# A change to a kernel

A Trainium2 kernel in Tile. Each change is traced through the code before it is run; then its result is given, and at the end why.

## The inputs

From the reference program:

~~~python
D_MODEL = 1024
BATCH = 1
SEQ = 512
DEPTH = 2
HEAD_DIM = 64
ROPE_THETA = 10000.0
NORM_EPS = 1e-6
NEG = -1e30
BRANCH_W = D_MODEL // 2
N_BRANCH = 4
NSA_HEADS = BRANCH_W // HEAD_DIM
NSA_KV = 2
NSA_R = NSA_HEADS // NSA_KV
CMP_LEN = 32
CMP_STRIDE = 16
CMP_HIDDEN = 256
SEL_LEN = 64
SEL_TOPK = 16
NSA_WINDOW = 512
SEL_Q_CHUNK = 32
FORCE_BONUS = 1e3
SWA_HEADS = BRANCH_W // HEAD_DIM
SWA_KV = 2
SWA_R = SWA_HEADS // SWA_KV
SWA_WINDOW = 128
Q_BLOCK = 128
CONV_CH = BRANCH_W
CONV_WIDTH = 31
POOL_CH = BRANCH_W
POOL_WINDOWS = (2, 4, 8, 16)
POOL_GROUPS = 4
POOL_GROUP_CH = POOL_CH // POOL_GROUPS
D_FF = ((8 * D_MODEL // 3) + 127) // 128 * 128
FFN_CONV_WIDTH = 3
IN_SIZES = (
    NSA_HEADS * HEAD_DIM,
    3 * 2 * NSA_KV * HEAD_DIM,
    3 * NSA_HEADS,
    SWA_HEADS * HEAD_DIM,
    2 * SWA_KV * HEAD_DIM,
    2 * CONV_CH,
    POOL_CH,
)
IN_COLS = sum(IN_SIZES)
kernel_name = "hybrid_nsa_conformer_pool_swa_block"
_drawn_inputs = setup_inputs
def setup_inputs(seed: int = 0) -> dict:
    key = jax.random.key(seed)
    ks = jax.random.split(key, 24)
    f32 = jnp.float32
    L = DEPTH
    def nrm(k, shape, scale):
        return jax.random.normal(k, shape, f32) * scale
    return {
        "x": nrm(ks[0], (BATCH, SEQ, D_MODEL), 1.0),
        "norm_mix_pre": 1.0 + nrm(ks[1], (L, D_MODEL), 0.05),
        "norm_mix_post": 1.0 + nrm(ks[2], (L, D_MODEL), 0.05),
        "norm_ffn_pre": 1.0 + nrm(ks[3], (L, D_MODEL), 0.05),
        "norm_ffn_post": 1.0 + nrm(ks[4], (L, D_MODEL), 0.05),
        "w_in": nrm(ks[5], (L, D_MODEL, IN_COLS), D_MODEL ** -0.5),
        "nsa_cmp_pos": nrm(ks[6], (L, 2, CMP_LEN, HEAD_DIM), 0.1),
        "nsa_cmp_w1": nrm(ks[7], (L, 2, CMP_LEN * HEAD_DIM, CMP_HIDDEN), (CMP_LEN * HEAD_DIM) ** -0.5),
        "nsa_cmp_w2": nrm(ks[8], (L, 2, CMP_HIDDEN, HEAD_DIM), CMP_HIDDEN ** -0.5),
        "swa_sinks": nrm(ks[9], (L, SWA_HEADS), 0.5),
        "conv_w": nrm(ks[10], (L, CONV_WIDTH, CONV_CH), CONV_WIDTH ** -0.5),
        "conv_b": nrm(ks[11], (L, CONV_CH), 0.01),
        "conv_ln_g": 1.0 + nrm(ks[12], (L, CONV_CH), 0.05),
        "conv_ln_b": nrm(ks[13], (L, CONV_CH), 0.01),
        "pool_w": nrm(ks[14], (L, POOL_GROUPS, POOL_GROUP_CH, POOL_GROUP_CH), POOL_GROUP_CH ** -0.5),
        "pool_scale": 1.0 + nrm(ks[15], (L, POOL_CH), 0.1),
        "w_branch": nrm(ks[16], (L, N_BRANCH, BRANCH_W, D_MODEL), BRANCH_W ** -0.5),
        "w_gate": nrm(ks[17], (L, D_MODEL, N_BRANCH * D_MODEL), D_MODEL ** -0.5),
        "w_o": nrm(ks[18], (L, D_MODEL, D_MODEL), D_MODEL ** -0.5),
        "ffn_w_up": nrm(ks[19], (L, D_MODEL, 2 * D_FF), D_MODEL ** -0.5),
        "ffn_conv_w": nrm(ks[20], (L, FFN_CONV_WIDTH, 2 * D_FF), FFN_CONV_WIDTH ** -0.5),
        "ffn_conv_b": nrm(ks[21], (L, 2 * D_FF), 0.01),
        "ffn_w_down": nrm(ks[22], (L, D_FF, D_MODEL), D_FF ** -0.5),
    }
def setup_inputs(seed=0):
    import zlib
    import numpy as np
    out = dict(_drawn_inputs(seed))
    spreads = {}
    factors = {'swa_sinks': 7.055, 'conv_b': 4.637, 'conv_ln_b': 8.0, 'ffn_conv_b': 4.932}
    for name, (base, spread) in spreads.items():
        noise = np.random.default_rng([zlib.crc32(name.encode()), seed]).standard_normal(out[name].shape)
        drawn = base * np.exp(spread * noise) if base else spread * noise
        out[name] = jnp.asarray(drawn.astype(out[name].dtype))
    for name, factor in factors.items():
        out[name] = (out[name] * factor).astype(out[name].dtype)
    return out
~~~

## The kernel

This version passes the check below. Parts that the changes do not touch are left out, as marked.

~~~python
from collections import deque
from contextlib import ExitStack
import numpy as np
import concourse.bass as bass
import concourse.tile as tile
from concourse import mybir
F32 = mybir.dt.float32
F32R = mybir.dt.float32r
AF = mybir.ActivationFunctionType
ALU = mybir.AluOpType
AX = mybir.AxisListType
PSUM = bass.MemoryType.PSUM
DRAM = bass.MemoryType.DRAM
L = 2
D = 1024
S = 512
DFF = 2816
NP_ = DFF // 128
EPS = 1e-6
BIG = 1e30
C_GELU = 0.7978845608028654
O_AKV = 512
O_AG = 1280
O_DQ = 1304
O_DKV = 1816
O_B = 2072
O_C = 3096
WMAX = 1024
def place(k):
    if k[0] == "fs":
        return (16, 32, 32, 16)[k[2]]
    return 16 if k[0] in ("up", "pw", "wo", "dn") else 0
def unit_width(k):
    if k[0] == "fs":
        return (1024, 1024, 0, 0)[k[2]]
    return {"vt": 816, "w2": 640, "pw": 512, "up": 512}.get(k[0], 1024)
P_CW, P_CB, P_LG, P_LB, P_PS, P_FW, P_FB, P_POS, P_SK = 0, 124, 128, 132, 136, 140, 272, 316, 348
NPRM = 356
C_COS, C_SIN, C_CM, C_DM, C_CMP, C_RM, C_PT, C_BD, C_ID = 0, 512, 1024, 1536, 1792, 1920, 1924, 1988, 1992
NCST = 2120
NG = 60
NRAW = 5
NSPL = 4
MANUAL = {mybir.EngineType.SP, mybir.EngineType.Pool}
LT = 3
SCA = 2
SCD = 3
F_C = 2.5
F_T = 2.8
F_V = 1.6
Y_X = 2.0
Y_G = 6.0
Y_R = 3.0
Y_K = 6.0
T_R = 1.0
T_K = 3.0
T_A = 5.5
T_Q = 3.0
T_C = 5.0
W_LO = 0.22
SLACK = 0.9
SLACK0 = 0.6
SLACK2 = 1.5
MAXB = 1.5
SEVEN = set(range(5, NP_ - 1))
EVERY = 13.5
FROM = 80.0
H_2 = 1.0
H_T = 3.0
class Null:
    def __getattr__(self, n):
        return self
    def __call__(self, *a, **k):
        return self
    def __getitem__(self, i):
        return self
    def __enter__(self):
        return self
    def __exit__(self, *a):
        return False
def build(tc, x, wts, prm, gains, cst, out, order=None):
    nc = tc.nc
    recording = order is None
    order = [] if recording else order
    V, A, G, T, SP = nc.vector, nc.scalar, nc.gpsimd, nc.tensor, nc.sync
    with ExitStack() as ctx:
        pool = lambda name, bufs, **k: ctx.enter_context(tc.tile_pool(name=name, bufs=bufs, **k))
        pc = pool("cst", 1)
        pw = pool("w", 1)
        pm = pool("m", 1)
        pg = pool("g", 1)
        ps_ = pool("ps", 1, space=PSUM)
        pd = pool("dr", 1, space=DRAM)
        ctx.enter_context(tc.manual_schedule(engines=MANUAL))
        uid = [0]
        def nm(s):
            uid[0] += 1
            return f"{s}{uid[0]}"
        def slot(w=512, dt=F32, name="g"):
            return pg.tile([128, w], dt, tag="g", bufs=NG, name=nm(name))
        def small(w=8, name="sm"):
            return pg.tile([128, w], F32, tag="sm", bufs=32, name=nm(name))
        def bank(name="ps"):
            return ps_.tile([128, 512], F32, tag="ps", bufs=8, name=nm(name))
        def f(t):
            return t.bitcast(F32)
        def dram(src, offset, ap):
            return src if recording else bass.AP(tensor=src.tensor, offset=src.offset + offset, ap=ap)
        offs = []
        o = 0
        for _, k in order:
            offs.append(o)
            o += 128 * unit_width(k)
        pos = {"dma": 0, "spl": 0, "use": 0}
        raw, parts = {}, {}
        def w_early(i):
            if recording:
                return
            raw[i] = [slot(name="br") for _ in range(2)]
            for h in range(2):
                SP.dma_start(raw[i][h], dram(wts, offs[i] + h * 512, [[1024, 128], [1, 512]]))
        def w_dma():
            while pos["dma"] < len(order) and sum(not isinstance(r, list) for r in raw.values()) < NRAW:
                i = pos["dma"]
                w = unit_width(order[i][1])
                key = order[i][1]
                blk = lambda j, c: dram(wts, offs[j] + c, [[1024, 128], [1, 512]])
                if key[0] == "fs" and key[2]:
                    t = sums[order[i][0], key[1]]
                    if key[2] == 3:
                        raw[i] = [slot(name="rs")]
                        SP.dma_start(raw[i][0], t[:, 1536:2048])
                    else:
                        raw[i] = pw.tile([128, WMAX], F32, tag="raw", bufs=NRAW, name=nm("raw"))
                        if key[2] == 1:
                            SP.dma_start(raw[i], t[:, 0:1024])
                        else:
                            SP.dma_start(raw[i][:, 0:512], t[:, 1024:1536])
                            SP.dma_start(raw[i][:, 512:1024], blk(order.index((order[i][0], ("fs", key[1], 1))), 512))
                elif i not in raw and w:
                    raw[i] = pw.tile([128, WMAX], F32, tag="raw", bufs=NRAW, name=nm("raw"))
                    SP.dma_start(raw[i][:, :w], dram(wts, offs[i], [[w, 128], [1, w]]))
                pos["dma"] += 1
        sums, presum = {}, deque()
        def sum_up(l):
            if recording:
                return
            steps = {}
            for i, (ll, key) in enumerate(order):
                if ll != l or key[0] != "fs" or key[2]:
                    continue
                n = len([k for k in sums if k[0] == l])
                t = sums[l, key[1]] = pd.tile([128, 2048], F32, name=nm("sum"))
                b = lambda j, c, w=512: dram(wts, offs[j] + c, [[1024, 128], [1, w]])
                s2, s1, s3, s4 = (t[:, c:c + 512] for c in (0, 512, 1024, 1536))
                def copies(i=i, t=t, b=b, s1=s1, s2=s2):
                    SP.dma_start(s1, b(i + 1, 0))
                    SP.dma_start(s2, b(i, 0))
                    SP.dma_start(t[:, 1024:2048], b(i, 0, 1024))
                def one(i=i, b=b, s1=s1, s3=s3):
                    G.dma_start(s1, b(i + 1, 512), accum_op=ALU.add)
                    G.dma_start(s3, b(i + 1, 0), accum_op=ALU.add)
                def two(s1=s1, s2=s2):
                    G.dma_start(s2, s1, accum_op=ALU.add)
                def three(s2=s2, s4=s4):
                    G.dma_start(s4, s2, accum_op=ALU.add)
# ... lines 167 to 171 left out
        def presums(us):
            credit_p[0] += us
            while presum and credit_p[0] >= EVERY:
                credit_p[0] -= EVERY
                for fn in presum.popleft():
                    fn()
        def split_tiles(i):
            ts = [pw.tile([128, WMAX + 128], F32R, tag=t, bufs=NSPL, name=nm(t)) for t in ("whi", "wlo")]
            return [t[:, place(order[i][1]):] for t in ts]
        def halves(i, *srcs):
            hi, lo = split_tiles(i)
            c = 0
            for s, n in srcs:
                A.activation(hi[:, c:c + n], s, AF.Copy)
                V.tensor_tensor(lo[:, c:c + n], s, f(hi[:, c:c + n]), op=ALU.subtract)
                c += n
            parts[i] = (hi, lo)
        def w_seven(i):
            r = raw.pop(i)
            halves(i, (r[0], 512) if isinstance(r, list) else (r, 1024))
        def w_split(q, roomy=False):
            if recording:
                return
            while pos["spl"] <= min(q, len(order) - 1):
                i = pos["spl"]
                w_dma()
                w = unit_width(order[i][1])
                if order[i][1][0] == "fs":
                    w_seven(i)
                    pos["spl"] += 1
                    w_dma()
                    continue
                r = raw.pop(i)
                if roomy:
                    hs, ls = [], []
                    for c in range(0, w, 512):
                        n = min(512, w - c)
                        hi, lo = slot(dt=F32R, name="bh"), slot(dt=F32R, name="bl")
                        src = r[c // 512] if isinstance(r, list) else r[:, c:c + n]
                        A.activation(hi[:, :n], src, AF.Copy)
                        V.tensor_tensor(lo[:, :n], src, f(hi[:, :n]), op=ALU.subtract)
                        hs.append(hi)
                        ls.append(lo)
                    parts[i] = (hs, ls)
                else:
                    hi, lo = split_tiles(i)
                    for c, s in ((0, r[0]), (512, r[1])) if isinstance(r, list) else ((0, r[:, :w]),):
                        n = 512 if isinstance(r, list) else w
                        A.activation(hi[:, c:c + n], s, AF.Copy)
                        V.tensor_tensor(lo[:, c:c + n], s, f(hi[:, c:c + n]), op=ALU.subtract)
                    parts[i] = (hi, lo)
                pos["spl"] += 1
                w_dma()
        def w_ahead(n=NSPL - 1):
            w_split(pos["use"] - 1 + n)
        def w_get(l, key):
            if recording:
                order.append((l, key))
                return nc, nc
            assert order[pos["use"]] == (l, key), (order[pos["use"]], key)
            w_split(pos["use"])
            p = parts.pop(pos["use"])
            pos["use"] += 1
            return p
        def wc(w, c, n=128):
            if isinstance(w, list):
                return w[c // 512][:, c % 512:c % 512 + n]
            return w[:, c:c + n]
        bg = deque()
        clk = {"pe": 0.0, "dve": 0.0, "slack": SLACK}
        def pe(us):
            clk["pe"] += us
        def dve(us):
            clk["dve"] = max(clk["dve"], clk["pe"]) + us
        def behind():
            return clk["dve"] - clk["pe"]
        due = []
        def later(us, fn):
            due.append([us, fn])
            due.sort(key=lambda e: e[0])
        def flush():
            while due:
                due.pop(0)[1]()
        def pump(us):
            for e in due:
                e[0] -= us
            while due and due[0][0] <= 0.0:
                due.pop(0)[1]()
            pe(us)
            presums(us)
            dve(W_LO * us)
            while bg and behind() < clk["slack"]:
                bg.popleft()()
        MM = 0.2133
        def mm(o, lhsT, rhs, start, stop, **kw):
            T.matmul(o, lhsT=lhsT, rhs=rhs, start=start, stop=stop, **kw)
        def t_group(ps, l, key, hi, lo):
            w, wl = w_get(l, key)
            n = len(hi)
            for kt in range(n):
# ... lines 272 to 275 left out
                if kt == n // 2:
                    w_ahead()
                if kt % 2 == 1:
                    pump(6 * MM)
                    yield 6 * MM
        def proj(ps, l, key):
            return t_group(ps, l, key, [hT_hi[:, k, :] for k in range(8)], [hT_lo[:, k, :] for k in range(8)])
        def run(g):
            for _ in g:
                pass
        def hilo(src, scale=1.0, name="hl"):
            dve(0.62)
            hi = slot(dt=F32R, name=name + "h")
            lo = slot(dt=F32R, name=name + "l")
            if scale == 1.0:
                A.activation(hi, src, AF.Copy)
                V.tensor_tensor(lo, src, f(hi), op=ALU.subtract)
            else:
                A.activation(hi, src, AF.Copy, scale=scale)
                V.scalar_tensor_tensor(lo, src, scale, f(hi), op0=ALU.mult, op1=ALU.subtract)
            return hi, lo
        def load_gain(l, j):
            r = []
            for h in range(2):
                g = slot(name="gain")
                SP.dma_start(g, dram(gains, (l * 4 + j) * D + h * 512, [[0, 128], [1, 512]]))
                r.append(g)
            return r
        def load_x(src, t):
            hs = []
            for h in range(2):
                s = slot(name="xr")
                SP.dma_start(s, src[t * 128:(t + 1) * 128, h * 512:(h + 1) * 512])
                hs.append(s)
            return hs
        def rstd(a0, a1):
            v = small()
            V.tensor_scalar(v[:, 0:1], a0, EPS, a1, op0=ALU.add, op1=ALU.add)
            G.tensor_tensor(v[:, 1:2], v[:, 0:1], mhalf[:, 0:1], op=ALU.pow)
            return v[:, 1:2]
        def sumsq(src):
            j = slot(name="junk")
            a = small()
            A.activation(j, src, AF.Square, scale=1.0 / 32.0, accum_out=a[:, 0:1])
            return a[:, 0:1]
        class PreNorm:
            def __init__(self, gain):
                self.gain, self.sq, self.r, self.y = gain, {}, {}, {}
            def square(self, t, xs):
                self.sq[t] = (xs, [sumsq(xs[h]) for h in range(2)])
            def root(self, t):
                self.r[t] = rstd(*self.sq[t][1])
            def scale(self, t):
                xs = self.sq.pop(t)[0]
                self.y[t] = []
                for h in range(2):
                    o = slot(name="yn")
                    V.scalar_tensor_tensor(o, xs[h], self.r[t], self.gain[h], op0=ALU.mult, op1=ALU.mult)
                    self.y[t].append(o)
            def turn(self, *ts):
                bs = {}
                for t in ts:
                    y = self.y.pop(t)
                    for h in range(2):
                        bs[t, h] = bank("tr")
                        for k in range(4):
                            T.transpose(bs[t, h][:, k * 128:k * 128 + 128], y[h][:, k * 128:k * 128 + 128], ident)
                        bv = bs[t, h].rearrange("p (k t) -> p k t", k=4)
                        A.activation(hT_hi[:, h * 4:h * 4 + 4, t * 128:t * 128 + 128], bv, AF.Copy)
                for h in range(2):
                    for t in ts:
                        r = slice(h * 4, h * 4 + 4), slice(t * 128, t * 128 + 128)
                        bv = bs[t, h].rearrange("p (k t) -> p k t", k=4)
                        V.tensor_tensor(hT_lo[:, r[0], r[1]], bv, f(hT_hi[:, r[0], r[1]]), op=ALU.subtract)
        region = ExitStack()
        ffn_order = ExitStack()
        def in_order(*engines):
            region.enter_context(tc.manual_schedule(engines=set(engines)))
        E_A, E_V, E_T = mybir.EngineType.Activation, mybir.EngineType.DVE, mybir.EngineType.PE
        def head(l, keys, hooks):
            ws = [w_get(l, k) for k in keys]
            banks = [bank("hd") for _ in keys]
            for p in range(2):
                q = slice(p * 256, p * 256 + 256)
                for m, (w, wl) in enumerate(ws):
                    for kt in range(8):
                        c = kt * 128
                        mm(banks[m][:, q], wc(w, c), hT_hi[:, kt, q], kt == 0, False)
                        mm(banks[m][:, q], wc(wl, c), hT_hi[:, kt, q], False, False)
                    for kt in range(8):
                        mm(banks[m][:, q], wc(w, kt * 128), hT_lo[:, kt, q], False, kt == 7)
                        if kt == 0:
                            hooks.get(p * len(keys) + m + 0.5, lambda: None)()
                    hooks.get(p * len(keys) + m + 1.0, lambda: None)()
                    if p == 1 or m >= 2:
                        w_ahead()
            region.close()
            return banks
        def split_act(act, n):
            for kt in sorted(act)[:n]:
                if isinstance(act[kt][1], float):
                    act[kt] = hilo(act[kt][0], scale=act[kt][1], name="f")
        def boundary(l, name, act, nu, gp, gn, xsrc, store):
            last = gn is None
            TAIL = 4
            gpost = load_gain(l, gp)
            pre, yg, xn, r = {}, {}, {}, {}
            def one(hf, t, u, w, wl, k):
                kt = 2 * u + k
                hi, lo = act[kt]
                c = k * 512
                q = slice(t * 128, t * 128 + 128)
                mm(banks[t], hi[:, q], wc(w, c, 512), kt == 0, False)
                mm(banks[t], hi[:, q], wc(wl, c, 512), False, False)
                mm(banks[t], lo[:, q], wc(w, c, 512), False, kt == 2 * nu - 1)
            def w_tail():
                q = pos["use"] + TAIL - 1
                w_split(q - 1)
                w_split(q if last else q + 1, True)
            banks = [bank("tk") for _ in range(4)]
            for u in range(nu):
                split_act(act, 2 * u + 8)
                w, wl = w_get(l, (name, 0, u))
                if u < nu - 1:
                    for k in range(2):
                        for t in range(4):
                            one(0, t, u, w, wl, k)
                        if k == 0:
                            w_ahead()
                else:
                    for t in range(4):
                        for k in range(2):
                            one(0, t, u, w, wl, k)
                        if t == 1:
                            w_ahead()
                            if nu == TAIL:
                                w_tail()
                        a = sumsq(banks[t])
                        o = slot(name="yg")
                        V.tensor_tensor(o, banks[t], gpost[0], op=ALU.mult)
                        pre[t] = (o, a)
            xres = {t: load_x(xsrc, t) for t in range(2)}
            pn = None if last else PreNorm(load_gain(*gn))
            banks = [bank("tk") for _ in range(4)]
            for u in range(nu - TAIL):
                w, wl = w_get(l, (name, 1, u))
                for k in range(2):
                    for t in range(4):
                        one(1, t, u, w, wl, k)
                    if k == 0:
                        w_ahead()
                        if u == nu - TAIL - 1:
                            w_tail()
            tail = [(u, w_get(l, (name, 1, u))) for u in range(nu - TAIL, nu)]
            ffn_order.close()
            if not last:
                in_order(E_A, E_V, E_T)
                w_split(pos["use"] + 3, True)
            def a(t):
                s = sumsq(banks[t])
                o = slot(name="yg")
                V.tensor_tensor(o, banks[t], gpost[1], op=ALU.mult)
                yg[t] = (pre[t][0], o)
                r[t] = rstd(pre[t][1], s)
            def b(t):
                xn[t] = []
                for h in range(2):
                    o = slot(name="xn")
                    V.scalar_tensor_tensor(o, yg[t][h], r[t], xres[t][h], op0=ALU.mult, op1=ALU.add)
                    SP.dma_start(store[t * 128:(t + 1) * 128, h * 512:(h + 1) * 512], o)
                    xn[t].append(o)
                if t < 2:
                    xres[t + 2] = load_x(xsrc, t + 2)
                if not last:
                    pn.square(t, xn.pop(t))
            def some(t, units):
                for u, (w, wl) in units:
                    for k in range(2):
                        one(1, t, u, w, wl, k)
            for t in range(4):
                some(t, tail[:TAIL // 2])
                if not last:
                    if t >= 2:
                        pn.turn(t - 2)
                    if t >= 1:
                        pn.root(t - 1)
                some(t, tail[TAIL // 2:])
                a(t)
                if not last and t >= 1:
                    pn.scale(t - 1)
                b(t)
            if last:
                return None
            pn.root(3)
            pn.scale(3)
            return {H_2: lambda: pn.turn(2), H_T: lambda: pn.turn(3)}
        ident = pc.tile([128, 128], F32, name="ident")
        cs = pc.tile([128, NCST - 128], F32, name="cs")
        cos = cs[:, C_COS:C_COS + 512]
        sin = cs[:, C_SIN:C_SIN + 512]
        cm = cs[:, C_CM:C_CM + 512]
        dm = cs[:, C_DM:C_DM + 256]
        cmpm = cs[:, C_CMP:C_CMP + 128].rearrange("p (q n) -> p q n", q=4)
        rowm = cs[:, C_RM:C_RM + 4]
        ptab = cs[:, C_PT:C_PT + 64].rearrange("p (g n) -> p g n", g=4)
        bdm = cs[:, C_BD:C_BD + 4]
        mhalf = pm.tile([128, 16], F32, name="mhalf")
        G.memset(mhalf, -0.5)
        prm_tile = lambda: pc.tile([128, NPRM + 8], F32, tag="prm", bufs=1, name=nm("prm"))
        pr = prm_tile()
        hT_hi = pc.tile([128, 8, 512], F32R, name="hT_hi")
        hT_lo = pc.tile([128, 8, 512], F32R, name="hT_lo")
        scr = {}
        for l in range(L):
            scr[l, 0] = pd.tile([S, D], F32, name=f"scr{l}a")
            if l < L - 1:
                scr[l, 1] = pd.tile([S, D], F32, name=f"scr{l}b")
        def load_prm(l, t):
            SP.dma_start(t[:, :NPRM], prm[l])
            return t
        def rope(pa, pb, r, scale=1.0):
            a = slot(name="ra")
            b = slot(name="rb")
            A.activation(a, pa, AF.Copy, scale=scale)
            A.activation(b, pb, AF.Copy, scale=scale)
            r1, t1, r2, t2 = (slot(name="rt") for _ in range(4))
            dve(3.7)
            V.tensor_tensor(r1, a, cos, op=ALU.mult)
            V.tensor_tensor(t1, b, sin, op=ALU.mult)
            V.tensor_tensor(r2, b, cos, op=ALU.mult)
            V.tensor_tensor(t2, a, sin, op=ALU.mult)
            V.tensor_tensor(r1, r1, t1, op=ALU.subtract)
            V.tensor_tensor(r2, r2, t2, op=ALU.add)
            later(T_R, lambda: r.extend((hilo(r1), hilo(r2))))
            return a, b
        def stack(dst, row, src, srow):
            G.dma_start(f(dst[row:row + 32, :]), f(src[srow:srow + 32, :]))
        def stack_q(r1, r2, h):
            q = slot(dt=F32R, name="Q")
            for i, s in enumerate((r1[0], r2[0], r1[1], r2[1])):
                stack(q, 32 * i, s, 32 * h)
            return q
        def stack_k(r1, r2, p):
            ks = []
            for part in range(2):
                k = slot(dt=F32R, name="K")
                for i in range(2):
                    stack(k, 64 * i, r1[part], p)
                    stack(k, 64 * i + 32, r2[part], p)
                ks.append(k)
            return ks
        hooks = {}
        for l in range(L):
            if l == 0:
                in_order(E_A, E_V)
            done = set()
            Q, K, Vt, cmpq = {}, {}, {}, {}
            O, mix, mhl = {}, {}, {}
            if l == 0:
                xs = [load_x(x, 0), load_x(x, 1)]
                gain = load_gain(0, 0)
                SP.dma_start(ident, cst[:, C_ID:])
                w_early(0)
                w_early(1)
                xs.append(load_x(x, 2))
                w_early(2)
                xs.append(load_x(x, 3))
                w_early(3)
                load_prm(0, pr)
                SP.dma_start(cs, cst[:, :C_ID])
                pn = PreNorm(gain)
                for t in range(2):
                    pn.square(t, xs[t])
                    pn.root(t)
                for t in range(2):
                    pn.scale(t)
                w_split(0, True)
                pn.turn(0, 1)
                w_split(1, True)
                pn.square(2, xs[2])
                pn.root(2)
                w_split(2, True)
                pn.scale(2)
                pn.square(3, xs[3])
                pn.root(3)
                w_split(3, True)
                pn.scale(3)
                hooks = {1.5: (lambda: pn.turn(2)), 2.5: (lambda: pn.turn(3))}
                xs = None
            nsink = small(name="nsink")
            V.tensor_scalar(nsink, pr[:, P_SK:P_SK + 8], -1.0, None, op0=ALU.mult)
            ka, kb, kcb, vcb = head(l, [("KA",), ("KB",), ("kc",), ("vc",)], hooks)
            hooks = {}
            sum_up(l)
            if not recording:
                for i, k in enumerate(order):
                    if k[0] == l and k[1][0] == "w1":
                        w_early(i)
            rk = []
            rope(ka, kb, rk)
            def stack_a(r, bi, g):
                K[bi, g] = stack_k(*r, (bi * 2 + g) * 32)
                done.add(("ka", bi, g))
            for j, (bi, g) in enumerate(((0, 0), (1, 0), (0, 1), (1, 1))):
                later(T_K + T_A * j, lambda r=rk, bi=bi, g=g: stack_a(r, bi, g))
            rk = None
            Fk = {}
            for kv, b in enumerate((kcb, vcb)):
                for g in range(2):
                    t = slot(name="F")
                    src = b[g * 64:g * 64 + 64, :]
                    A.activation(t[0:64, :], src, AF.Copy)
                    V.tensor_copy(t[64:128, 0:511], src[:, 1:512])
                    Fk[kv, g] = t
            def q_proj(name, g):
                b1, b2 = bank(), bank()
                yield from proj(b1, l, (name, g, 0))
                yield from proj(b2, l, (name, g, 1))
                r = []
                a, b = rope(b1, b2, r, -0.125)
                if name == "qa":
                    cmpq[g] = (hilo(a), hilo(b))
                    done.add(("cq", g))
                Q[name, g] = {}
                def put(h):
                    Q[name, g][h] = stack_q(*r, h)
                    done.add((name, g, h))
                for h in range(4):
                    later(T_Q + 2.7 * h, lambda h=h: put(h))
            run(q_proj("qa", 0))
            X = {(kv, jq): slot(dt=F32R, name="X") for kv in range(2) for jq in range(4)}
            def build_x(kv, g):
                dve(1.6)
                xt = slot(name="xs")
                xv = xt.rearrange("p (j n) -> p j n", n=32)
                fv = Fk.pop((kv, g)).rearrange("p (n b) -> p b n", b=16)
                V.memset(xv[:, :, 31:32], 0.0)
                for hf in range(2):
                    ps = pr[:, P_POS + kv * 16 + hf * 8:P_POS + kv * 16 + hf * 8 + 8]
                    V.tensor_tensor(xv[:, hf * 8:hf * 8 + 8, 0:31], fv[:, 0:16:2, hf:hf + 31],
                                    ps[:, :, None].to_broadcast([128, 8, 31]), op=ALU.add)
                for jq in range(4):
                    d = X[kv, jq].rearrange("p (j c) -> p j c", c=128)
                    s = xv[:, jq * 4:jq * 4 + 4, :]
                    dh = d[:, :, g * 32:g * 32 + 32]
                    A.activation(dh, s, AF.Copy)
                    V.tensor_tensor(d[:, :, 64 + g * 32:96 + g * 32], s, f(dh), op=ALU.subtract)
            ga = slot(name="ga")
            gav = ga[:, 0:96].rearrange("p (t c) -> p t c", t=4)
            def v_proj():
                vb = [bank("vt") for _ in range(4)]
                for u in range(4):
                    w, wl = w_get(l, ("vt", u))
                    for k in range(2):
                        kt = 2 * u + k
                        c = k * 408
                        for t in range(4):
                            q = slice(t * 128, t * 128 + 128)
                            mm(vb[t][:, :408], hT_hi[:, kt, q], wc(w, c, 408), kt == 0, False)
                            mm(vb[t][:, :408], hT_hi[:, kt, q], wc(wl, c, 408), False, False)
                            mm(vb[t][:, :408], hT_lo[:, kt, q], wc(w, c, 408), False, kt == 7)
# ... lines 637 to 639 left out
                        if k == 0:
                            w_ahead()
                for br in range(3):
                    Vt[br] = [slot(dt=F32R, name="V").rearrange("p (t g c) -> p t g c", t=2, g=2) for _ in range(2)]
# ... lines 644 to 656 left out
            def compress():
# ... lines 658 to 662 left out
                for kv in range(2):
                    b = bank()
                    for jq in range(4):
# ... lines 666 to 669 left out
                        for j in range(4):
# ... lines 671 to 673 left out
                            if j == 1:
                                w_ahead()
                        yield F_C
                    tmp = slot(name="ht")
# ... lines 678 to 715 left out
                for g in range(2):
                    for hh in range(2):
                        for i, (wi, gi) in enumerate(((0, 0), (1, 0), (0, 1))):
                            mm(b2[:, g * 64:g * 64 + 64], grv[gi][:, hh, g, :], w2v[wi][:, hh, :],
                               hh == 0 and i == 0, hh == 1 and i == 2)
                w_ahead()
                kbd = slot(name="kbd")
                for xh in range(2):
# ... lines 724 to 728 left out
                cmpk["k"] = hilo(kbd, name="kb")
                vc = slot(dt=F32R, name="Vc")[:, :256].rearrange("p (g c) -> p g c", g=2)
                bv = b2[:, :128].rearrange("p (g c) -> p g c", g=2)
                A.activation(vc[:, :, 0:64], bv, AF.Copy)
                V.tensor_tensor(vc[:, :, 64:128], bv, f(vc[:, :, 0:64]), op=ALU.subtract)
                cmpk["v"] = vc
                yield Y_K
            uC = {}
# ... lines 737 to 754 left out
                def parts_():
                    uC[i] = hilo(p)
                    done.add(("c", i))
                later(T_C, parts_)
            def c_mix():
                w, wl = w_get(l, ("pw",))
                for i in range(4):
                    b = bank()
                    uh, ul = uC.pop(i)
                    mm(b, wc(w, i * 128), uh, True, False)
                    mm(b, wc(w, i * 128), ul, False, False)
                    mm(b, wc(wl, i * 128), uh, False, True)
                    pe(0.64)
                    o = slot(name="co")
                    A.activation(o, b, AF.Copy, scale=pr[:, P_PS + i:P_PS + i + 1])
                    O[2, i] = hilo(o, name="oC")
                w_ahead()
                yield 0.0
            def gates(n, first=False, last=False):
                oh = [O[n, k][0] for k in range(4)]
                ol = [O[n, k][1] for k in range(4)]
                for k in range(4):
                    del O[n, k]
                for d in range(8):
                    b2 = bank()
                    yield from t_group(b2, l, ("up", n, d), oh, ol)
                    b1 = bank()
                    yield from proj(b1, l, ("gate", n, d))
# ... lines 783 to 788 left out
                    else:
                        V.scalar_tensor_tensor(th, th, 1.0, b2, op0=ALU.add, op1=ALU.mult)
                        V.tensor_tensor(mix[d], mix[d], th, op=ALU.add)
                    if last:
                        mhl[d] = hilo(mix.pop(d), scale=0.5, name="mx")
            ct, acc = {}, {}
            def conv_ops(i):
                w = pr[:, P_CW + i * 31:P_CW + i * 31 + 31]
                def first():
                    dve(0.35)
                    acc[i] = slot(name="acc")
                    V.tensor_scalar(acc[i], ct[i], w[:, 30:31], None, op0=ALU.mult)
                def tap(k):
                    dve(0.66)
                    V.scalar_tensor_tensor(acc[i][:, k:], ct[i][:, :512 - k], w[:, 30 - k:31 - k], acc[i][:, k:],
                                           op0=ALU.mult, op1=ALU.add)
                def fin():
                    dve(0.4)
                    del ct[i]
                    V.tensor_scalar(acc[i], acc[i], 0.5, pr[:, P_CB + i:P_CB + i + 1], op0=ALU.mult, op1=ALU.add)
                    done.add(("conv", i))
                bg.extend([first] + [lambda k=k: tap(k) for k in range(1, 31)] + [fin])
            def b_proj(i):
                pa = bank()
                yield from proj(pa, l, ("b", i))
                pg_ = bank()
                yield from proj(pg_, l, ("b", 4 + i))
                dve(0.66)
                th = slot(name="bth")
                A.activation(th, pg_, AF.Tanh, scale=0.5)
                ct[i] = slot(name="ct")
                V.scalar_tensor_tensor(ct[i], th, 1.0, pa, op0=ALU.add, op1=ALU.mult)
                conv_ops(i)
            def b_norm():
                xn = {}
                for t in range(4):
# ... lines 825 to 832 left out
                    V.tensor_scalar(mv[:, 2:3], mv[:, 1:2], EPS, None, op0=ALU.add)
                    G.tensor_tensor(mv[:, 3:4], mv[:, 2:3], mhalf[:, 0:1], op=ALU.pow)
                    xn[t] = slot(name="xn")
                    V.tensor_scalar(xn[t], b, mv[:, 0:1], mv[:, 3:4], op0=ALU.subtract, op1=ALU.mult)
# ... lines 837 to 863 left out
                def parts_():
                    dve(1.24)
                    for r in (r1, r2):
                        hi, lo = slot(dt=F32R, name="kh"), slot(dt=F32R, name="kl")
                        A.activation(hi[0:64, :], r, AF.Copy)
                        V.tensor_tensor(lo[0:64, :], r, f(hi[0:64, :]), op=ALU.subtract)
                        hl.append((hi, lo))
                def put(g):
                    K[2, g] = stack_k(hl[0], hl[1], 32 * g)
                    done.add(("kd", g))
# ... lines 874 to 877 left out
            def cmp_scores(g):
# ... lines 879 to 883 left out
                for t in range(4):
                    q = slice(t * 128, t * 128 + 128)
                    o = b[:, q]
                    for xh, (qh, ql) in enumerate(((ah, al), (bh, bl))):
                        kc = slice(xh * 256 + g * 128, xh * 256 + g * 128 + 128)
                        mm(o, qh[:, q], kb_hi[:, kc], xh == 0, False)
                        mm(o, qh[:, q], kb_lo[:, kc], False, False)
                        mm(o, ql[:, q], kb_hi[:, kc], False, xh == 1)
                p = slot(name="pc")
                p4 = p.rearrange("p (t h n) -> p t h n", t=4, h=4)
                p3 = p.rearrange("p (m n) -> p m n", n=32)
# ... lines 895 to 901 left out
            def cmp_norm(g):
                flush()
                dve(1.5)
                p, sm = pcT[g]
                p3 = p.rearrange("p (m n) -> p m n", n=32)
                V.tensor_reduce(sm, p3, AX.X, ALU.add)
                V.reciprocal(sm, sm)
                V.tensor_tensor(sm.rearrange("p (t h) -> p t h", t=4), sm.rearrange("p (t h) -> p t h", t=4),
                                gav[:, :, g * 4:g * 4 + 4], op=ALU.mult)
                V.tensor_tensor(p3, p3, sm[:, :, None].to_broadcast([128, 16, 32]), op=ALU.mult)
                pcT[g] = p
            def cmp_trans(g):
                pe(0.43)
                b = bank("cmpT")
                for t in range(4):
                    q = slice(t * 128, t * 128 + 128)
                    T.transpose(b[:, q], pcT[g][:, q], ident)
                pcT[g] = hilo(b, name="pcT")
            sm_state = {}
            def scale_p(p, r, on_act):
                if on_act:
                    A.activation(p, p, AF.Copy, scale=r)
                else:
                    V.tensor_scalar(p, p, r, None, op0=ALU.mult)
            def scores(u):
# ... lines 927 to 935 left out
                P = {3: p3, 2: p2[:, 0:384], 0: p2[:, 384:512], 1: p1[:, 0:256]}
                B = {3: b3, 2: b2[:, 0:384], 0: b2[:, 384:512], 1: b1[:, 0:256]}
                for i in (1, 2, 0, 3):
                    W = 128 * (i + 1)
                    qs = q[:, i * 128:i * 128 + 128]
                    mm(B[i], qs, k1[:, :W], True, False)
                    mm(B[i], qs, k2[:, :W], False, True)
                for i in (1, 2, 0, 3):
                    V.tensor_tensor_reduce(P[i], B[i], cm[:, 384 - 128 * i:512], 1.0, 3e38, ALU.add, ALU.min,
# ... lines 945 to 947 left out
            def norm_p(u):
                dve(0.9)
                br, h = u
                P, sm = sm_state[u]
                V.reciprocal(sm[:, 0:4], sm[:, 0:4])
                V.tensor_tensor(sm[:, 0:4], sm[:, 0:4], gav[:, :, br * 8 + h], op=ALU.mult)
                for i in (3, 1, 2, 0):
                    scale_p(P[i], sm[:, i:i + 1], i >= SCA)
                sm_state[u] = P
            def trans(u):
                P = sm_state[u]
# ... lines 959 to 961 left out
                B = {0: ba, 1: bb[:, 0:384], 3: bb[:, 384:512], 2: bc[:, 0:256]}
# ... lines 963 to 974 left out
                def join():
                    dve(0.65)
                    tmp = slot(name="ot")
                    A.activation(tmp[0:64, :], b[64:128, :], AF.Copy)
                    k = n, h // 2
                    if h % 2 == 0:
                        ob[k] = slot(name="ob")
                    V.tensor_tensor(ob[k][(h % 2) * 64:(h % 2) * 64 + 64, :], b[0:64, :], tmp[0:64, :], op=ALU.add)
                def parts_():
                    O[n, h // 2] = hilo(ob.pop((n, h // 2)), name="oA")
                    if h == 7:
                        done.add(flag)
# ... lines 987 to 989 left out
            def vtile(br, g, j):
                return Vt[br][j // 2][:, j % 2, g, :]
            def pv(u):
                br, h = u
                g = h // 4
                PT = sm_state.pop(u)
                if br == 1:
                    obank[h] = bank("o")
                    r = slice((h % 4) * 32, (h % 4) * 32 + 32)
                    ph, pl = pcT[g]
                    mm(obank[h], cmpk["v"][r, g, :], ph[r, :], True, False)
                    mm(obank[h], cmpk["v"][r, g, :], pl[r, :], False, False)
                b = obank[h]
# ... lines 1003 to 1010 left out
            def d_scores(u):
# ... lines 1012 to 1020 left out
                P, B = {}, {}
# ... lines 1022 to 1025 left out
                for i in range(4):
                    k0 = max(0, i - 1) * 128
                    qs = q[:, i * 128:i * 128 + 128]
                    mm(B[i], qs, k1[:, k0:i * 128 + 128], True, False)
                    mm(B[i], qs, k2[:, k0:i * 128 + 128], False, True)
                for i in range(4):
                    V.tensor_tensor_reduce(P[i], B[i], dm[:, (128 if i == 0 else 0):256], 1.0, nsink[:, h:h + 1],
# ... lines 1033 to 1037 left out
            def d_norm_p(u):
                dve(0.8)
                P, sm, es = sm_state[u]
                V.tensor_tensor(sm[:, 0:4], sm[:, 0:4], es[:, 0:4], op=ALU.add)
                V.reciprocal(sm[:, 0:4], sm[:, 0:4])
                for i in range(4):
                    scale_p(P[i], sm[:, i:i + 1], i >= SCD)
                sm_state[u] = P
            def d_trans(u):
                P = sm_state[u]
# ... lines 1048 to 1062 left out
            def d_pv(u):
                h = u[1]
                g = h // 4
                PT = sm_state.pop(u)
                b = bank("o")
                for j in range(4):
                    vs = vtile(2, g, j)
                    o = b[:, j * 128:min(512, j * 128 + 256)]
                    mm(o, vs, PT[j][0], j == 0, False, skip_group_check=True)
                    mm(o, vs, PT[j][1], False, j == 3, skip_group_check=True)
                pe(0.75)
                combine(3, h, b, "D")
            SC = {"cmp": lambda u: cmp_scores(u[1]), "d": d_scores}
            TR = {"cmp": lambda u: cmp_trans(u[1]), "d": d_trans}
            PV = {"cmp": lambda u: None, "d": d_pv}
            NP = {"cmp": lambda u: cmp_norm(u[1]), "d": d_norm_p}
# ... lines 1079 to 1119 left out
            def fill_gen():
# ... lines 1121 to 1131 left out
                yield from c_mix()
                yield from gates(2, first=True)
                yield ("wait", "A")
                yield from gates(0)
                yield ("wait", "D")
                yield from gates(3)
                yield ("wait", "B")
                yield from gates(1, last=True)
            fill = fill_gen()
            state = {"blocked": None, "alive": True}
            def step():
                if state["blocked"] is not None:
# ... lines 1144 to 1159 left out
            for want in main_gen():
# ... lines 1161 to 1170 left out
                credit += want
                while (credit > 0 or behind() > MAXB) and state["alive"]:
                    r = step()
                    if r is None:
# ... lines 1175 to 1180 left out
            while presum:
                presums(EVERY)
            hooks = boundary(l, "wo", mhl, 4, 1, (l, 2), x if l == 0 else scr[l - 1, 1], scr[l, 0])
            mhl = None
            fa = {}
            nb = slot(name="nb")
            V.tensor_scalar(nb[:, 0:NP_], pr[:, P_FB + NP_:P_FB + 2 * NP_], -1.0, None, op0=ALU.mult)
            def ffn_pair(i, bs, sign=1.0):
                w = lambda k, s: pr[:, P_FW + k * 44 + s * NP_ + i:P_FW + k * 44 + s * NP_ + i + 1]
                us = [slot(name="fu") for _ in range(2)]
                for s in range(2):
                    j = P_FB + s * NP_ + i
# ... lines 1193 to 1200 left out
                fa[i] = us[1], sign
            hb = head(l, [("fu", 0), ("fu", NP_), ("fu", 1), ("fu", NP_ + 1)], hooks)
            ffn_pair(0, hb[0:2])
            ffn_pair(1, hb[2:4])
            ffn_order.enter_context(tc.manual_schedule(engines={E_T}))
            hb = None
            def v2(t):
                return t.rearrange("p (k t) -> p k t", k=2)
            form = {n: [] for n in ("d1", "d2", "d3", "d4")}
            def forms(h):
                def block(t, k, q):
                    return f(t[:, k * 4 + h * 2:k * 4 + h * 2 + 2, q * 256:q * 256 + 256])
# ... lines 1213 to 1230 left out
            def side(n, kt):
                if n in form:
                    return [t[:, (kt % 2) * 256:(kt % 2) * 256 + 256] for t in form[n][kt // 2]]
                k, q = n
                return [t[:, k * 4 + kt, q * 256:q * 256 + 256] for t in (hT_hi, hT_lo)]
            def product(b, w, c, n, first):
                o = b[:, 0:256]
                kw = {} if first else {"skip_group_check": True}
                for kt in range(4):
                    hi, lo = side(n, kt)
                    k = c + kt * 128
                    mm(o, wc(w[0], k), hi, first and kt == 0, False, **kw)
                    mm(o, wc(w[0], k), lo, False, False, **kw)
                    mm(o, wc(w[1], k), hi, False, kt == 3, **kw)
            rest = []
            def more():
                if rest:
                    rest.pop(0)()
            def seven(i):
                ba, bb, be = bank("sa"), bank("sb"), bank("se")
                sa, sb = slot(name="ca"), slot(name="cb")
                L_, R_ = slice(0, 256), slice(256, 512)
                w0 = w_get(l, ("fs", i, 0))
                w_ahead(1)
                product(ba, w0, 0, (0, 0), True)
                A.activation(sa[:, L_], ba[:, L_], AF.Copy)
                w_ahead(2)
                more()
                product(bb, w0, 512, (1, 0), True)
                V.tensor_tensor(bb[:, L_], bb[:, L_], sa[:, L_], op=ALU.add)
                w1 = w_get(l, ("fs", i, 1))
                w_ahead(2)
                product(ba, w1, 0, "d2", False)
                A.activation(sa[:, R_], ba[:, L_], AF.Copy)
                w_ahead()
                more()
                product(be, w1, 512, "d1", True)
                w2 = w_get(l, ("fs", i, 2))
                product(ba, w2, 0, "d3", False)
                A.activation(sb[:, L_], ba[:, L_], AF.Copy)
                w_ahead()
                def four():
                    product(ba, w2, 512, "d4", False)
                    V.tensor_tensor(ba[:, R_], be[:, L_], sb[:, L_], op=ALU.add)
                def three():
                    w3 = w_get(l, ("fs", i, 3))
                    product(be, w3, 0, (1, 1), False)
                    V.tensor_tensor(bb[:, R_], be[:, L_], sa[:, R_], op=ALU.add)
                    ffn_pair(i, [bb, ba], -1.0)
                rest.extend((four, three))
            forms(0)
            for i in range(2, NP_):
# ... lines 1283 to 1288 left out
                for s in range(2):
                    b = bank()
                    for k, _ in enumerate(proj(b, l, ("fu", s * NP_ + i))):
                        if k % 2 == 1 and s == 0:
                            more()
# ... lines 1294 to 1301 left out
            if not lastl:
                pr = load_prm(l + 1, prm_tile())
            hooks = boundary(l, "dn", fa, NP_ // 2, 3, None if lastl else (l + 1, 0), scr[l, 0],
                             out if lastl else scr[l, 1])
            fa = None
    return order
def _tables():
# ... lines 1309 to 1314 left out
    c[:, C_COS:C_COS + 512] = np.tile(np.cos(ang).T, (4, 1))
    c[:, C_SIN:C_SIN + 512] = np.tile(np.sin(ang).T, (4, 1))
# ... lines 1317 to 1331 left out
def _pack(inp, order):
    r = np.arange
    w_in, w_gate, w_br = inp["w_in"], inp["w_gate"], inp["w_branch"]
    def kt(w):
        k, n = w.shape
        return w.reshape(k // 128, 128, n).transpose(1, 0, 2).reshape(128, -1)
    def akv(b, kv, g, lo, n):
        return O_AKV + ((b * 2 + kv) * 2 + g) * 64 + lo + r(n)
    cat = np.concatenate
    def unit(l, k):
        W = w_in[l]
        n = k[0]
        if n == "kc":
            return kt(W[:, O_AKV:O_AKV + 128])
        if n == "vc":
            return kt(W[:, O_AKV + 128:O_AKV + 256])
        if n in ("KA", "KB"):
            lo = 0 if n == "KA" else 32
            return kt(W[:, cat([akv(b, 0, g, lo, 32) for b in (1, 2) for g in (0, 1)])])
        if n in ("qa", "qd"):
# ... lines 1352 to 1362 left out
        if n == "vt":
            cols = cat([akv(1, 1, 0, 0, 128), akv(2, 1, 0, 0, 128), O_DKV + 128 + r(128), O_AG + r(24)])
            return kt(W[k[1] * 256:k[1] * 256 + 256][:, cols])
        if n == "pw":
            return inp["pool_w"][l].transpose(1, 0, 2).reshape(128, 512)
        if n == "c":
# ... lines 1369 to 1371 left out
        if n == "gate":
            o = k[1] * D + k[2] * 128
            return kt(w_gate[l][:, o:o + 128])
        if n == "up":
            return kt(w_br[l, k[1]][:, k[2] * 128:k[2] * 128 + 128])
        if n == "wo":
            return kt(inp["w_o"][l][k[2] * 256:k[2] * 256 + 256, k[1] * 512:k[1] * 512 + 512])
        if n == "fs":
            if k[2] >= 2:
                return np.zeros((128, 0), np.float32)
            return kt(inp["ffn_w_up"][l][:, (k[2] * NP_ + k[1]) * 128:(k[2] * NP_ + k[1]) * 128 + 128])
        if n == "fu":
            return kt(inp["ffn_w_up"][l][:, k[1] * 128:k[1] * 128 + 128])
        if n == "dn":
            return kt(inp["ffn_w_down"][l][k[2] * 256:k[2] * 256 + 256, k[1] * 512:k[1] * 512 + 512])
    parts = []
# ... lines 1388 to 1404 left out
def kernel(**inputs):
# ... lines 1406 to 1414 left out
    args = {n: nc.dram_tensor(n, a.shape, F32, kind="ExternalInput").ap() for n, a in arrays.items()}
    o = nc.dram_tensor("out_0_dram", (S, D), F32, kind="ExternalOutput").ap()
    with tile.TileContext(nc, schedule_with_timeline_sim=True) as tc:
        build(tc, out=o, order=order, **args)
    r = run_bass_kernel_spmd(nc, [arrays], core_ids=[0])
    return r.results[0]["out_0_dram"].reshape(1, S, D)
~~~

## The check

Each version is built for the chip and then run in the instruction-level simulator with its race detector on. The run must end, and the outputs must be finite and agree with the reference within bounds. A version can fail by a data race, a semaphore race, a deadlock, NaN or inf, wrong values, a read of memory that it has not written, or a refusal by the build. The simulator fills memory that was never written with NaN and refuses most reads of bytes that still belong to an earlier tile. Tile gives a tile its slot at its first write; tiles of one tag take their slots in the order in which the code first writes them, while other ready work may be reordered; a deadlock over slots is found when the kernel is built. The race detector takes semaphore waits and drains, with what follows from them, as order. Queue order serves between TensorE's matmuls and transposes, except in the row-tile case below; on another engine it does not order a compute instruction's write after an earlier compute instruction's read, whatever the distance. It also counts as data races, when nothing orders them, two engines on one PSUM bank and 32-partition quadrant, reads included; two matmuls from different row tiles of one tiling mode into one bank and quadrant; and two Pool instructions in which different Q7 cores both read or both write the same 16 partitions, the cores being counted from each operand's start partition. A wait on an engine's compute instruction covers its earlier compute instructions. Most reads of SBUF or PSUM bytes last written under another tensor's name are refused, padding included.

## Change 1, to the kernel above

~~~diff
--- before.py
+++ after.py
@@ -26,10 +26,9 @@
 O_B = 2072
 O_C = 3096
 WMAX = 1024
+HEAD = {("KA",), ("KB",), ("kc",), ("vc",), ("fu", 0), ("fu", 1), ("fu", DFF // 128), ("fu", DFF // 128 + 1)}
 def place(k):
-    if k[0] == "fs":
-        return (16, 32, 32, 16)[k[2]]
-    return 16 if k[0] in ("up", "pw", "wo", "dn") else 0
+    return 16 if k[0] == "fs" or k in HEAD else 0
 def unit_width(k):
     if k[0] == "fs":
         return (1024, 1024, 0, 0)[k[2]]
@@ -87,7 +86,6 @@
         pool = lambda name, bufs, **k: ctx.enter_context(tc.tile_pool(name=name, bufs=bufs, **k))
         pc = pool("cst", 1)
         pw = pool("w", 1)
-        pm = pool("m", 1)
         pg = pool("g", 1)
         ps_ = pool("ps", 1, space=PSUM)
         pd = pool("dr", 1, space=DRAM)
@@ -367,8 +365,8 @@
                         if kt == 0:
                             hooks.get(p * len(keys) + m + 0.5, lambda: None)()
                     hooks.get(p * len(keys) + m + 1.0, lambda: None)()
-                    if p == 1 or m >= 2:
-                        w_ahead()
+                    if p == 1:
+                        w_ahead(m + 1)
             region.close()
             return banks
         def split_act(act, n):
@@ -391,7 +389,7 @@
             def w_tail():
                 q = pos["use"] + TAIL - 1
                 w_split(q - 1)
-                w_split(q if last else q + 1, True)
+                w_split(q, True)
             banks = [bank("tk") for _ in range(4)]
             for u in range(nu):
                 split_act(act, 2 * u + 8)
@@ -430,7 +428,7 @@
             ffn_order.close()
             if not last:
                 in_order(E_A, E_V, E_T)
-                w_split(pos["use"] + 3, True)
+                w_split(pos["use"] + 3)
             def a(t):
                 s = sumsq(banks[t])
                 o = slot(name="yg")
@@ -479,7 +477,7 @@
         rowm = cs[:, C_RM:C_RM + 4]
         ptab = cs[:, C_PT:C_PT + 64].rearrange("p (g n) -> p g n", g=4)
         bdm = cs[:, C_BD:C_BD + 4]
-        mhalf = pm.tile([128, 16], F32, name="mhalf")
+        mhalf = pc.tile([128, 16], F32, name="mhalf")
         G.memset(mhalf, -0.5)
         prm_tile = lambda: pc.tile([128, NPRM + 8], F32, tag="prm", bufs=1, name=nm("prm"))
         pr = prm_tile()
@@ -549,16 +547,16 @@
                     pn.root(t)
                 for t in range(2):
                     pn.scale(t)
-                w_split(0, True)
+                w_split(0)
                 pn.turn(0, 1)
-                w_split(1, True)
+                w_split(1)
                 pn.square(2, xs[2])
                 pn.root(2)
-                w_split(2, True)
+                w_split(2)
                 pn.scale(2)
                 pn.square(3, xs[3])
                 pn.root(3)
-                w_split(3, True)
+                w_split(3)
                 pn.scale(3)
                 hooks = {1.5: (lambda: pn.turn(2)), 2.5: (lambda: pn.turn(3))}
                 xs = None
~~~

### Trace

1. The hunks, in order.
 - `HEAD = {...}` and `place`: the column offset inside a split tile becomes 16 for "fs" and the eight head keys, 0 otherwise. Touches the pool tags `whi` and `wlo`.
 - `pm = pool("m", 1)` is removed.
 - `head`: `w_ahead()` at `p == 1 or m >= 2` becomes `w_ahead(m + 1)` at `p == 1`. Touches the split ring.
 - `w_tail`: `w_split(q if last else q + 1, True)` becomes `w_split(q, True)`. Touches `g` slots.
 - `boundary`: `w_split(pos["use"] + 3, True)` loses `True`, so those four units go to the `whi`/`wlo` ring instead of `g` slots.
 - `mhalf` moves from `pm` to `pc`.
 - Layer 0 opening: `w_split(0..3)` lose `True`, so the ring is used there as well.

2. Can the offset run past a tile? `pw.tile([128, WMAX + 128], F32R, ...)` is 1152 columns. With offset 16, 1136 are left, and the widest unit takes 1024. Writer and readers share the sliced view returned by `[t[:, place(order[i][1]):] for t in ts]`, so every byte read lies in a range the split wrote. `k in HEAD` hashes tuples such as `("fu", 22)`; `DFF // 128` is 22, which equals `NP_`. The offset is 64 bytes, a multiple of the fp32 size. Nothing goes wrong here.

3. Does `mhalf` lose its writer? `G.memset(mhalf, -0.5)` still directly follows the allocation, and the tile has its own name among the constants. It is [128, 16] fp32, 64 bytes of data per partition, moved between pools, so total space hardly changes. `pm` has no other use in the printed lines. Closed by that memset.

4. Layer 0 opening, by hand. `w_early(0)` to `w_early(3)` make `raw[0..3]` lists of two slots. `w_split(0)` without `roomy` takes `split_tiles(0)`, then the list branch `((0, r[0]), (512, r[1]))` with n = 512: columns 0-511 and 512-1023 of hi and lo are written. Units 1, 2 and 3 follow the same way. After `w_split(3)` the ring (`NSPL = 4`) holds KA, KB, kc, vc: exactly four. No fifth split precedes `head`. The question of an over-full ring here closes on the count.

5. Layer 0 `head`. The four `w_get` calls move `use` to 4. In the p = 0 pass nothing is split any more. The hooks 1.5 and 2.5 emit `turn(2)` and `turn(3)` during p = 0, ahead of the p = 1 matmuls that read columns 256-511. At p = 1, m = 0, after KA's last matmul, `w_ahead(1)` gives `w_split(4 - 1 + 1)` = unit 4, which takes KA's slot. Then m = 1 gives unit 5 in KB's slot, m = 2 unit 6, m = 3 unit 7. Each first write is emitted after the last read of the unit it displaces. ScalarE and VectorE, held in order, then wait only for TensorE work whose inputs are already emitted. The new counts fit the ring of four at this place.

6. The next use is `boundary(l, "wo", mhl, 4, ...)` in layer 0, where nu = 4 = TAIL. First half, u = 3: after `w_get`, `use` is the index of (wo,1,0); call it T0. At t == 1, `w_ahead()` is `w_split(T0 - 1 + 3)`, so T0, T1, T2 are split into the ring. The ring now holds (wo,0,3), T0, T1, T2: full at four.

7. Still there, `w_tail()` sets q = T0 + 3. `w_split(q - 1)` has nothing to do, being already at T2. `w_split(q, True)` splits T3 into `g` slots. Before the change this call also went to q + 1, the first head unit H0 = ("fu", 0), in `g` slots. Now H0 is left for later.

8. `for u in range(nu - TAIL)` has no trips. `tail = [(u, w_get(...)) ...]` takes T0 to T3; all are split, so `use` becomes H0. Then `in_order(E_A, E_V, E_T)` is entered, and `w_split(pos["use"] + 3)` asks for H0, H1, H2, H3 through `split_tiles`. Is there room? (wo,0,3) has had its last reads emitted, in the u = 3 loop that has ended, so H0 takes its slot. The ring is then T0, T1, T2, H0, again full. H1 needs one of T0, T1, T2 to be released.

9. When are those released? Their readers are in the loop `for t in range(4): some(t, tail[:TAIL // 2]) ... some(t, tail[TAIL // 2:])`, which is emitted after the `w_split`. T0 and T1 are last read in `some(3, tail[:2])`; T2 is last read in `some(3, tail[2:])`. So H1's first write, `A.activation(hi[:, c:c + n], s, AF.Copy)`, waits for a TensorE matmul of t = 3.

10. Could TensorE reach t = 3 without ScalarE and VectorE? The order of all three is fixed by `in_order`. ScalarE stands at H1's copy. Behind it in ScalarE order are `sumsq(banks[0])` in `a(0)` and the squares in `b(0)`. VectorE stands at H1's subtraction, `V.tensor_tensor(lo[:, c:c + n], s, f(hi[:, c:c + n]), ...)`, or at the latest there; behind it are the `yg` multiply, the `rstd` sums, the residual adds and `pn.scale(0)`.

11. TensorE runs `some(0, ...)` and `some(1, ...)` with no need of those engines, since `banks` are four tiles and the activations were split earlier. At t = 2 it runs `some(2, tail[:2])`, then `pn.turn(0)`: `T.transpose(bs[t, h][...], y[h][...], ident)` reads `y`, written by `pn.scale(0)` on VectorE, which depends on `root(0)`, `square(0)`, `rstd` and `sumsq(banks[0])`. These sit behind H1's split on ScalarE and VectorE. `some(3, tail[:2])` comes after `turn(0)` in TensorE order, so it cannot be issued.

12. The cycle is therefore: H1's first write waits for T0's release; T0's release waits for `some(3, ...)`; that waits behind `turn(0)` on TensorE; `turn(0)` waits for `scale(0)` on VectorE; that waits behind H1's split. Could another slot free up? T3 lies in `g` slots and frees no ring tile. Every other ring tile is live until t = 3, or is H0, which `head` reads later still. The engine orders are fixed, so no other schedule exists.

13. Does the same happen at `dn` of layer 0? There u = 6 of the second half calls `w_ahead()` and `w_tail()`, with (dn,1,6), T0, T1, T2 in the ring, so the later `w_split` meets the same wall. It lies after the first. For `dn` of layer 1 `last` is true, and that `w_split` is skipped.

14. The omitted lines (`gates`, `c_mix`, `t_group` and others) do not bear on this: the ring contents at the `wo` boundary follow from the printed `w_ahead`, `w_tail` and `w_get`.

15. Weighing: offsets, constants and the layer 0 head close. The ring over-subscription at the first boundary is certain on every schedule, since four head units want slots while three tail units are still unread. The forecast is a slot deadlock, found when the kernel is built.

Verdict before the run: it deadlocks (chance of passing: 3 in 100).

### Result

The version deadlocked.

~~~text
DeadlockException: Deadlock detected!
Tile whi1254_5950 (needed by I-5952, InstActivation from kernel.py::218) is waiting for a slot of tag 'whi' of pool 'w' (bufs=4); all of that tag's slots are held by whi1215_5818, whi1218_5848, whi1224_5883, whi1251_5944.
Tile raw1256_5954 (needed by I-5955, InstDMACopy from kernel.py::140) is waiting for a slot of tag 'raw' of pool 'w' (bufs=5); all of that tag's slots are held by raw1217_5822, raw1220_5852, raw1226_5887, raw1231_5897, raw1253_5948.
If the tiles on a line above must be live at the same time, raise bufs= for their tag or give some of them another tag.
  line 1415, in kernel: with tile.TileContext(nc, schedule_with_timeline_sim=True) as tc:
~~~

## Trying a fix

Steps 8 to 12 found it: `whi1215`, `whi1218`, `whi1224` and `whi1251` fill the four `whi` slots, and `whi1254`, H1's, waits at line 218. `raw1256` waits in consequence. The repair moves the split behind the tail matmuls, keeping the ring.

~~~diff
--- before.py
+++ after.py
@@ -429,5 +429,4 @@
             if not last:
                 in_order(E_A, E_V, E_T)
-                w_split(pos["use"] + 3)
             def a(t):
                 s = sumsq(banks[t])
@@ -466,4 +465,5 @@
                 return None
             pn.root(3)
+            w_split(pos["use"] + 3)
             pn.scale(3)
             return {H_2: lambda: pn.turn(2), H_T: lambda: pn.turn(3)}
~~~

All reads of T0 to T2 now precede the split, so H0 to H3 can take all four ring slots, and no queued TensorE work before those releases waits on them. `dn` of layer 0 follows the same path. Five raw tiles are already loaded, and `g` demand does not grow. Some risk remains in the omitted lines and in the deeper `w_ahead(m + 1)`, which the first deadlock hid in later phases. Chance of passing: 85 in 100.

The patched version passed the check.

The pass confirms that moving the split behind the tail matmuls ends the slot deadlock at the `wo` boundaries and at `dn` of layer 0, which share `boundary`. It cures the fault. The ring, the offsets and the new `w_ahead` counts stay, though no run tested those hunks alone. Given up is the chance to split the head units during the tail matmuls. The patched version was not run on a chip.

## Why change 1 failed

The deciding rule comes from the check and the message: a tile takes its slot at its first write. H1's first write finds every slot of its tag held; the first of them comes free only after matmuls of t = 3, and these stand on TensorE behind `turn(0)`, which needs work queued behind that write on ScalarE and VectorE. Before the change, `w_split(pos["use"] + 3, True)` protected these lines: it put H1 to H3 in `g` slots, where `w_tail` had already put H0, so they asked the ring for nothing while T0 to T2 were unread.

On a chip. The build stops while the instructions are being ordered, so no program exists and nothing reaches a chip.

The trace in hindsight. Steps 8 to 12 decide the case, and they hold.

Step 6 is false in "so T0, T1, T2 are split into the ring" for the `w_ahead()` at t == 1. With n = 3, T0 was already split at u = 1 and T1 at u = 2; only T2 is split there. The full ring of four stands.

Step 13 names a second boundary, `dn` of layer 0. The failing build stopped with a deadlock and does not show the second one; the patched version moves the split at both. The offsets, `mhalf` and the layer 0 head in steps 2 to 5 were not simulated in the failing version; they are part of the patched version, which passed. Step 14 is false in counting `c_mix` among the omitted lines: it is printed whole. Its conclusion, that the ring contents follow from printed lines, holds.

To carry over. When prefetched tiles move from a roomy pool to a small ring, count the ring's live tiles at that split. If the tiles to be displaced have their last reads emitted behind the split, check whether those reads wait, by data or by a held engine order, for anything that stands behind the split. If they do, there can be a cycle.
